# A change to a kernel

A Trainium2 kernel in raw Bass. Each change is traced through the code before it is run; then its result is given, and at the end why.

## The inputs

From the reference program:

~~~python
D_MODEL = 1024
BATCH = 1
SEQ = 256
DEPTH = 2
D_MIX = D_MODEL
N_GROUPS = 4
GROUP_WIDTH = D_MIX // N_GROUPS
HEAD_DIM = 64
N_HEADS_GROUP = GROUP_WIDTH // HEAD_DIM
CONF_KERNEL = 31
SHORT_KERNEL = 3
FFN_KERNEL = 3
D_FF = 2816
BLOCK_Q = 128
RET_CHUNK = 128
ROPE_BASE = 10000.0
NORM_EPS = 1e-6
N_IN_SLICES = 12
D_IN = N_IN_SLICES * GROUP_WIDTH
DEPTH_2 = 1
GRID_W = 64
CTX_LEN = 256
NH_M = 4
DQK_M = D_MODEL // 8
DV_M = D_MODEL // 4
MLSTM_CHUNK = 128
NH_D = 8
DH_D = D_MODEL // 16
Q_BLOCK = 128
N_EXPERTS = 32
TOP_K = 4
D_FF_2 = D_MODEL
SWIGLU_LIMIT = 7.0
SWIGLU_ALPHA = 1.702
EXPERT_BLOCK = 128
SPLIT_SIZES = (NH_M * DQK_M, NH_M * DQK_M, NH_M * DV_M, 4 * NH_M, NH_M * DV_M,
               NH_D * 2 * DH_D, NH_D * 2 * DH_D, NH_D * 2 * DH_D, D_MODEL, D_MODEL)
IN_COLS = sum(SPLIT_SIZES)
_drawn_inputs = setup_inputs
def setup_inputs(seed=0):
    out = dict(first_inputs(seed))
    for name, value in second_inputs(seed + 1).items():
        if name != "x":
            out[name + "_2"] = value
    return out
def setup_inputs(seed=0):
    import zlib
    import numpy as np
    out = dict(_drawn_inputs(seed))
    spreads = {}
    factors = {'conf_ln_b': 4.476,
     'ctx_2': 2.887,
     'ada_b_2': 4.112,
     'norm1_g_2': 8.0,
     'norm2_g_2': 6.953,
     'mlstm_gate_b_2': 2.72,
     'mlstm_norm_g_2': 8.0,
     'diff_lambda_2': 8.0,
     'diff_norm_g_2': 8.0,
     'router_b_2': 8.0,
     'exp_b1_2': 28.921,
     'exp_b2_2': 64.0,
     'final_norm_g_2': 8.979}
    for name, (base, spread) in spreads.items():
        noise = np.random.default_rng([zlib.crc32(name.encode()), seed]).standard_normal(out[name].shape)
        drawn = base * np.exp(spread * noise) if base else spread * noise
        out[name] = jnp.asarray(drawn.astype(out[name].dtype))
    for name, factor in factors.items():
        out[name] = (out[name] * factor).astype(out[name].dtype)
    return out
~~~

## The kernel

This version passes the check below. Parts that the changes do not touch are left out, as marked.

~~~python
from contextlib import ExitStack
import numpy as np
import concourse.bass as bass
from concourse import mybir
F32 = mybir.dt.float32
F32R = mybir.dt.float32r
ALU = mybir.AluOpType
ACT = mybir.ActivationFunctionType
AX = mybir.AxisListType.X
P = 128
T = 256
TT = T // P
D = 1024
KC = D // P
DEPTH = 2
GW = 256
HD = 64
NH = GW // HD
CONF_K = 31
SC_K = 3
# ... lines 21 to 27 left out
CAT_AT = XHAT_AT + 2 * 2048
HALF = 2048
TILE_ORDER = ((0, 0), (1, 0), (0, 1), (1, 1), (2, 0), (2, 1), (3, 0), (3, 1))
ROW_SLICES = (4, 5, 6, 7, 8)
# ... lines 32 to 71 left out
        decay.append(np.concatenate([diag, full, diag], axis=1) * SCALE)
# ... lines 73 to 112 left out
NHM, DQK, DV = 4, 128, 256
ST = 2 * TT
S = ST * P
NHD, DHD = 8, 64
N_EXP, TOP_K = 32, 4
CAP = 64
PAIRS = N_EXP // 2
# ... lines 120 to 130 left out
def shape_constants2():
# ... lines 132 to 142 left out
    first = (d % (2 * nf)) < nf
# ... lines 144 to 185 left out
B2_BANKS = [("CT", i, i) for i in range(4)] + [("XT", i, 4 + i) for i in range(4)]
# ... lines 187 to 202 left out
for _h in range(NHD):
# ... lines 204 to 207 left out
    B2_BANKS += [("O", _h, 5)]
for _g in (0, 1):
    B2_BANKS += ([("pa", 2, 4)] if _g else []) + [("pa", 2 * _g + 1, 7), ("pb", 2 * _g, 6), ("pb", 2 * _g + 1, 5)]
    B2_BANKS += [("BT", i, i) for i in range(4)] if _g == 0 else []
# ... lines 212 to 221 stand in the diff
PACKED_KINDS = [slot for slot in B2_SLOTS if slot[0] not in ("wa", "wb", "wo")]
def bank_rounds(items):
    used, where = [0] * 8, {}
    for kind, i, b in items:
# ... lines 226 to 232 left out
    if key in MOE_WHERE:
        b, n = MOE_WHERE[key]
        return b, l * MOE_FILLS[b] + (DEPTH * LAYER_FILLS[b] + B2_FILLS[b] + n)
    if key in B2_WHERE:
# ... lines 237 to 240 left out
def build_program(nc, w, out):
    with ExitStack() as ctx:
        def sb(name, n, p=P):
            return ctx.enter_context(nc.sbuf_tensor(name, [p, n], F32))
        def sem(name):
            return ctx.enter_context(nc.semaphore(name))
        psum = ctx.enter_context(nc.psum_tensor("psum", [P, 8, 512], F32))
# ... lines 248 to 271 left out
        ident, ones, suffix = cst("ident"), cst("ones"), cst("suffix")
# ... lines 273 to 387 left out
        b1_rows, b1_split = (f(CAT_AT + 2048, 2 * D) for f in (at, split_at))
# ... lines 389 to 394 left out
        xgT = at(mid, KC * P, KC, P)
        pick = at(mid + 1024, TT * P, TT, P)
        pick_gated = at(mid + 1280, TT * P, TT, P)
        spread_T = at(mid + 1536, T)
# ... lines 399 to 401 left out
        actT = at(low, KC * P, KC, P)
        pick_e = split_at(low + 1024, P)
        gT = at(low + 1152, T)
        out_sb = at(CAT_AT, D)
        routed_at = [SPARE]
        def routed(n, *shape):
            a = routed_at[0]
            routed_at[0] += n
            assert routed_at[0] <= SPARE + 1536
            return shaped(const[:, a:a + n], shape)
        n_wide = N_EXP + 4
        logits, others, exps = (routed(TT * n_wide, TT, n_wide) for _ in range(3))
# ... lines 414 to 420 stand in the diff
        small = sb("small", 672)
        small_at = [0]
        def tiny(n, *shape):
            a = small_at[0]
# ... lines 425 to 427 left out
        modT = tiny(64, 32, 2)
        scale1, shift1 = tiny(16, 2, KC), tiny(16, 2, KC)
        scale2 = tiny(KC)
# ... lines 431 to 447 left out
        evacuated = [sem(f"bank{b}_evacuated") for b in range(8)]
# ... lines 449 to 464 left out
        rq_ready, rk_ready, ret_var_ready, ret_std_ready, ret_ready = (
            sem(n) for n in ("rq_ready", "rk_ready", "ret_var_ready", "ret_std_ready", "ret_ready"))
        conf_ready, conf_sq_ready, conf_normed, conf_cat = (
            sem(n) for n in ("conf_conv_ready", "conf_sq_ready", "conf_normed", "conf_cat_ready"))
        sc_cat = sem("sc_cat_ready")
        tap_ready, silu_ready, ff_ready = (sem(n) for n in ("first_tap_ready", "silu_ready", "ff_ready"))
        out_stored = sem("out_stored")
# ... lines 472 to 475 left out
        (early_loaded, ctx_loaded, g_bias_loaded, norm_row_loaded, late_loaded, siluc_ready, scale1_ready, ctx_hat_ready,
         gate_abs_ready, gate_log_ready, gate_ready, cummax_ready, m_neg_ready, decay_exp_ready,
         h_ready, h_normed, lam_sum_ready, lam_exp_ready, qk_ready, row_max_ready, probs_ready,
         attn_ready, b_normed, y_ready) = (sem(n) for n in names)
        pairs_step, mask_ready, exp_ready, gates_ready, passes_ready = (
            sem(n) for n in ("pairs_step", "chosen_ready", "exp_ready", "expert_gates_ready", "passes_ready"))
        picks_ready, sig_ready, hidden_ready, combined, out_ready = (
            sem(n) for n in ("picks_ready", "glu_sigmoid_ready", "hidden_ready", "pair_combined", "out_ready"))
        expert_slot_free, b1_loaded, b2_loaded = sem("expert_slot_free"), sem("b1_rows_loaded"), sem("b2_rows_loaded")
        out_high_ready, out_split_ready = sem("w_out_high_ready"), sem("w_out_split_ready")
        cat_high_ready, cat_split_ready = sem("cat_high_ready"), sem("cat_split_ready")
        third_part_loaded = sem("third_slot_part_loaded")
# ... lines 488 to 496 stand in the diff
            b = i % 2 if i >= 16 else 0
            n = i + 1 if i < 16 else 16 * (b == 0) + (i - 16) // 2 + 1
            return cond_chunks[b], cond_loaded[b], 16 * n
        def bank_of(key):
            return earlier_fills(key, 0)[0]
        def fill(pe, key, l):
            b, n = earlier_fills(key, l)
            pe.wait_ge(evacuated[b], n + 1)
            return psum[:, b, :]
        def take(eng, key, l):
            b, n = earlier_fills(key, l)
            eng.wait_ge(filled[b], n + 1)
            return psum[:, b, :]
        def after_evacuation(eng, key, l):
            b, n = earlier_fills(key, l)
            eng.wait_ge(evacuated[b], n + 2)
# ... lines 513 to 515 left out
        def half_ready(eng, h, l):
            eng.wait_ge(half_loaded[h % RING], 16 * (l * LAYER_ROUNDS + (h // RING + 1)))
# ... lines 518 to 527 left out
        def unit_weights(n, v):
            slot, j = UNITS[n]
            kind, g = LAYER_SLOTS[slot]
            rows = kind == "in" and 2 * g + j // 2 in ROW_SLICES
            n_k = 1 if kind == "down" else 4 if rows else KC
# ... lines 533 to 612 left out
        def place_of(n, odd):
            return (n + 2 * odd) % PAIR_RING
        def expert_place(n, odd):
            s_ = place_of(n, odd)
            if s_ == 1:
# ... lines 618 to 629 stand in the diff
                pair(j + 1, j + 1, 0)
# ... lines 631 to 640 stand in the diff
        def load_mixer_rows(eng, l):
            eng.dma_start(mix_row[:, 0:D], w["norm_mix_post"][l:l + 1, :].partition_broadcast(P)).then_inc(mix_rows_loaded, 16)
            eng.dma_start(mix_row[:, D:], w["ret_norm_g"][l:l + 1, :].partition_broadcast(P)).then_inc(mix_rows_loaded, 16)
        def load_ffn_parameters(eng, l):
            eng.dma_start(cols[:, COL_FFN_PRE:N_COLS], w["cols"][l][:, COL_FFN_PRE:N_COLS]).then_inc(ffn_par_loaded, 16)
            eng.dma_start(ffn_row, w["norm_ffn_post"][l:l + 1, :].partition_broadcast(P)).then_inc(ffn_par_loaded, 16)
# ... lines 647 to 650 left out
        def _(sp):
# ... lines 652 to 676 left out
            def load_cond():
                i = n_cond[0]
                n_cond[0] += 1
                to, loaded, _ = cond_place(i)
# ... lines 681 to 688 left out
            for l in range(DEPTH):
                for n in range(len(LAYER_SLOTS)):
                    load_slot(l, n)
                    if l == 0 and n == 1:
# ... lines 693 to 695 left out
                        sp.dma_start(cond_work[:, 0:2 * D], w["c_rows"].partition_broadcast(P)).then_inc(c_loaded, 16)
# ... lines 697 to 709 left out
            def pair(it, j, odd, part=None):
                for n, (kind, q) in enumerate(PAIR_SLOTS):
                    src = w["exp_w1_2" if kind == "w1" else "exp_w2_2"][j, q]
                    to = expert_place(n, odd)
                    loaded = expert_loaded[place_of(n, odd)]
                    if part == "first" and n == 2:
                        sp.wait_ge(w_split, DEPTH * len(UNITS) + len(B2_UNITS) - 4)
                        sp.dma_start(to[:, 0:2 * HALF], src[:, 0:2 * HALF]).then_inc(third_part_loaded, 16)
                        sp.wait_ge(w_split, DEPTH * len(UNITS) + len(B2_UNITS))
# ... lines 719 to 738 stand in the diff
            for i in range(4):
                t, half = divmod(i, 2)
                cut = slice(512 * half, 512 * half + 512)
                sp.wait_ge(out_ready, i + 1)
                sp.dma_start(out[t * P:(t + 1) * P, cut], xhat[:, t, cut]).then_inc(out_stored, 16)
            sp.wait_ge(out_stored, 64)
        @block.gpsimd
        def _(pool):
# ... lines 747 to 750 left out
            for dst, src in ((flatten(gate_w), w["gate_w_2"]),
# ... lines 752 to 756 left out
                pool.dma_start(dst, src).then_inc(early_loaded, 16)
            pool.dma_start(ctx_row, w["ctx_2"].rearrange("b (t p) d -> p (b t) d", p=P)).then_inc(ctx_loaded, 16)
            for i, c0 in enumerate((2 * D, 5 * D)):
                pool.dma_start(g_rows[:, i, :], w["ada_b_2"][:, c0:c0 + D].partition_broadcast(P)).then_inc(g_bias_loaded, 16)
# ... lines 761 to 775 left out
        def _(act):
# ... lines 777 to 781 left out
            def flat(v):
                return v.rearrange("p a b -> p (a b)")
# ... lines 784 to 810 left out
            def evac(key, l, out_, in_, func=ACT.Copy, **kw):
                nc.scalar.activation(out_, in_, func, **kw).then_inc(evacuated[bank_of(key)], 1)
# ... lines 813 to 953 left out
            def second():
# ... lines 955 to 1094 left out
                                             scale=1.0 / D)
                evac(("R", 3), l, flat(xT[:, 6:8, :]), take(act, ("R", 3), l))
                evac(("LP", 0), l, logit_parts, take(act, ("LP", 0), l)[:, 0:T])
                act.wait_ge(mask_ready, 1)
# ... lines 1099 to 1121 stand in the diff
                        act.wait_ge(combined, 3 * PAIRS * n + (1 + t if half else 0))
                        i = 2 * t + half
                        step(nc.scalar.activation(xhat[:, t, 512 * half:512 * half + 512], psum[:, i, :], ACT.Square,
                                                  accum_out=half_sumsq[:, i:i + 1]), l)
# ... lines 1126 to 1136 left out
        def _(dve):
            n_step = [0]
            def step(ins, l, wait=True):
                n_step[0] += 1
                ins.then_inc(dve_step, 1)
                if wait:
# ... lines 1143 to 1191 left out
            def conditioning(i, v):
                chunk, loaded, n = cond_place(i)
# ... lines 1194 to 1220 left out
            def layer(l):
# ... lines 1222 to 1236 left out
                def conf_taps(lo, hi):
                    for k in range(lo, hi):
                        for c in (0, 1):
                            wk = cols[:, COL_CONF_W + 2 * k + c:COL_CONF_W + 2 * k + c + 1]
                            src = conf_pad[:, c, k:k + T]
# ... lines 1242 to 1298 left out
                for k in range(SC_K):
                    for c in (0, 1):
                        wk = cols[:, COL_SC_W + 2 * k + c:COL_SC_W + 2 * k + c + 1]
                        src = sc_pad[:, c, k:k + T]
                        if k == 0:
                            step(nc.vector.tensor_scalar(sc_c[:, c, :], src, wk, None, ALU.mult), l, wait=False)
                        else:
                            dve.wait_ge(dve_step, n_step[0] - 1)
                            step(nc.vector.scalar_tensor_tensor(out=sc_c[:, c, :], in0=src, scalar=wk,
                                                                in1=sc_c[:, c, :], op0=ALU.mult, op1=ALU.add),
                                 l, wait=k == SC_K - 1 and c == 1)
# ... lines 1310 to 1396 left out
            def second():
# ... lines 1398 to 1720 left out
                for t in range(TT):
                    ins = nc.vector.scalar_tensor_tensor(out=by_pair(pair_slot)[:, t], in0=pairs(b[:, t * N_EXP:(t + 1) * N_EXP]),
                                                         scalar=1.0, in1=pairs(chosen[:, t, :]), op0=ALU.add, op1=ALU.mult)
                    if t == 0:
                        step(ins, l, wait=False)
                ins.then_inc(evacuated[bank_of(("PC", 0))], 1)
                after_evacuation(dve, ("PC", 0), l)
                step(nc.vector.tensor_scalar(pair_slot, pair_slot, -1.0, None, ALU.add), l)
                def expert_gates():
                    dve.wait_ge(exp_ready, 1)
                    step(nc.vector.tensor_tensor(gate_row, exps[:, :, 0:N_EXP], chosen, ALU.mult), l)
                    step(nc.vector.tensor_reduce(gate_sum, gate_row, AX, ALU.add), l)
                    step(nc.vector.reciprocal(gate_inv, gate_sum), l)
                    nc.vector.tensor_tensor(gate_row, gate_row, gate_inv.unsqueeze(2).broadcast_to([P, TT, N_EXP]), ALU.mult
                                            ).then_inc(gates_ready, 1)
                    dve.wait_ge(gates_ready, 1)
                    for t in range(TT):
                        step(nc.vector.tensor_copy(by_pair(pair_gate)[:, t], pairs(gate_row[:, t, :])), l, wait=t == 1)
                def count_passes():
                    b = take(dve, ("CN", 0), l)
                    nc.vector.tensor_reduce(most, b[:, 0:N_EXP], AX, ALU.max).then_inc(evacuated[bank_of(("CN", 0))], 1)
                    after_evacuation(dve, ("CN", 0), l)
                    step(nc.vector.tensor_scalar(n_pass, most, float(CAP), 1.0, ALU.is_gt, ALU.add), l)
                    for k in range(2, T // CAP):
                        step(nc.vector.scalar_tensor_tensor(out=n_pass, in0=most, scalar=float(k * CAP), in1=n_pass,
# ... lines 1746 to 1751 stand in the diff
                        n_pair_step[0] += 1
# ... lines 1753 to 1774 stand in the diff
                        nc.vector.tensor_tensor(b2_rows[0:N_EXP, :], b2_rows[0:N_EXP, :], g_rows[0:N_EXP, 1, :], ALU.mult
                                                ).then_inc(b2_scaled, 1)
                        low_ = slice(N_EXP, 2 * N_EXP)
                        dve.wait_ge(b1_high_ready, 1)
                        nc.vector.tensor_tensor(b1_split[low_, :], b1_rows[low_, :], b1_high[low_, :], ALU.subtract
                                                ).then_inc(b1_split_ready, 1)
                    for n in (0, 1):
                        nc.vector.tensor_scalar(glu[n], take(dve, ("GLU", n), it), LIMIT, None, ALU.min
                                                ).then_inc(evacuated[bank_of(("GLU", n))], 1)
                        nc.vector.tensor_scalar(lin[n], take(dve, ("LIN", n), it), LIMIT, -LIMIT, ALU.min, ALU.max
                                                ).then_inc(evacuated[bank_of(("LIN", n))], 1)
                        after_evacuation(dve, ("LIN", n), it)
                        pair_step(nc.vector.scalar_tensor_tensor(out=lin[n], in0=lin[n], scalar=1.0, in1=glu[n],
                                                                 op0=ALU.add, op1=ALU.mult))
                        dve.wait_ge(sig_ready, 2 * it + (n + 1))
# ... lines 1790 to 1801 stand in the diff
                    for half in (0, 1):
                        cut = slice(512 * half, 512 * half + 512)
                        nc.vector.scalar_tensor_tensor(out=xhat[:, t, cut], in0=psum[:, 2 * t + half, :],
                                                       scalar=rinv[:, t:t + 1], in1=final_row[:, cut],
# ... lines 1806 to 1811 left out
        def _(pe):
            def mm(out_, lhsT, rhs, first=True, last=True):
                return nc.tensor.matmul(out_, lhsT, rhs, start=first, stop=last)
            def done(ins, key):
                ins.then_inc(filled[bank_of(key)], 1)
# ... lines 1817 to 1820 left out
            def transposed(key0, l, n, rows=xhat, wait=True):
# ... lines 1822 to 1834 left out
            def turn(key, l, t):
# ... lines 1836 to 1848 left out
            def diagonal_scores(key, l, keysT, queries, c):
                rows = [slice(HD * m, HD * m + HD) for m in (0, 1)]
# ... lines 1851 to 1855 left out
            def tokens_down(key, l, n, lhs, ks, first, last, free, banks=range(4)):
                wt = slot_ready(pe, n, l, 4)
# ... lines 1858 to 1866 left out
            def second():
# ... lines 1868 to 1884 left out
                def column_units_by_rows(b, kind, s):
                    units = []
                    for k in range(KC):
                        if k % 2 == 0:
                            pe.wait_ge(u_ready, k // 2 + 1)
                        for c in (0, 1):
                            if k == 0:
                                units.append(next_unit(kind, s, c))
                            for i, (a, v) in enumerate(PASSES):
                                ins = nc.tensor.matmul(b[:, c * T:(c + 1) * T], units[c][a][:, k, :], u_split[v][:, k, T:],
                                                       start=k + c + i == 0, stop=k == KC - 1 and i == 2,
                                                       skip_group_check=True)
# ... lines 1897 to 1942 left out
                def token_rows(key, s, tiles, second=None, within_first=None):
                    skip_slot(key, s)
                    for j in range(4):
# ... lines 1946 to 1948 left out
                        order = list(enumerate(tiles))
                        if j == 0 and within_first:
                            order = order[2:] + order[:2]
# ... lines 1952 to 2068 left out
                for h in range(NHD):
                    pe.wait_ge(qk_ready, h + 1)
                    for i in range(4):
                        t, m = divmod(i, 2)
                        b = fill(pe, ("S", 4 * h + i), l)
                        rows = slice(DHD * m, DHD * m + DHD)
# ... lines 2075 to 2154 left out
                pe.sem_inc(combined, 2)
                def start_sum(i):
                    t, n = divmod(i, 2)
                    fill(pe, ("YM", i), l)
                    sum_up(i, ident, x[:, t, 512 * n:512 * n + 512], True)
# ... lines 2160 to 2162 left out
                for kk in (0, 1):
                    for i in (2 * kk, 2 * kk + 1):
                        after_evacuation(pe, ("R", i), l)
                    for q in range(4):
# ... lines 2167 to 2172 stand in the diff
                for t in range(TT):
                    ins = mm(b[:, t * N_EXP:(t + 1) * N_EXP], logit_parts[:, t * P:(t + 1) * P], cst2("pick"))
                done(ins, ("L", 0))
                start_sum(2)
# ... lines 2177 to 2179 left out
                before = cst2("before")
                mm(b[:, 0:N_EXP], before, chosen[:, 0, :])
                mm(b[:, N_EXP:2 * N_EXP], ones, chosen[:, 0, :], True, False)
                done(mm(b[:, N_EXP:2 * N_EXP], before, chosen[:, 1, :], False, True), ("PC", 0))
# ... lines 2184 to 2206 stand in the diff
                            k = 4 * g + c
# ... lines 2208 to 2278 stand in the diff
                                              wt[xx](k, 512 * n, 512 * n + 512), q + k == 0, q + k == 4)
                                if xx and q and k == 3:
# ... lines 2281 to 2293 stand in the diff
                        if rows_of and k % 2 == 0:
                            after_evacuation(pe, (rows_of, k // 2), l)
                            after_evacuation(pe, (rows_of, 4 + k // 2), l)
                        for i, (a, v) in enumerate(PASSES):
                            ins = mm(b, wu[a][:, k, :], hT_split[:, v, k, :], k + i == 0, k == KC - 1 and i == 2)
                    return ins
                def project(s):
                    for i in (2 * s, 2 * s + 1):
                        b = fill(pe, ("s", i), l)
                        for j in (0, 1):
# ... lines 2304 to 2308 left out
                            else:
                                for c in (0, 1):
                                    for k in range(4):
                                        for q, (a, v) in enumerate(PASSES):
                                            ins = nc.tensor.matmul(
                                                b[:, c * T:(c + 1) * T], hT_split[:, v, 4 * j + k, c * P:(c + 1) * P],
                                                wu[a][:, k, :], start=j + c + k + q == 0, stop=j == 1 and k == 3 and q == 2,
                                                skip_group_check=True)
# ... lines 2317 to 2359 left out
                for c in (0, 1):
                    b = fill(pe, ("SB", c), l)
                    for h in (2 * c, 2 * c + 1):
                        pe.wait_ge(sb_attn, NH * l + h + 1)
                        rows = slice((h % 2) * HD, (h % 2 + 1) * HD)
# ... lines 2365 to 2410 left out
                for n in range(MIX_UNITS, len(UNITS) - 2):
# ... lines 2412 to 2415 left out
                    last = item_of_layer_unit(n) is not None
# ... lines 2417 to 2462 left out
    return np.ascontiguousarray(np.concatenate([chunks(inputs[n]) for n in names], axis=2))
def pack_cols2(inputs):
    ada = np.asarray(inputs["ada_b_2"])[0].reshape(6, D)[[0, 1, 3, 4]].reshape(-1)
    flat = np.concatenate([np.asarray(inputs["norm1_g_2"])[0], np.asarray(inputs["norm2_g_2"])[0], ada])
# ... lines 2467 to 2471 left out
def pack_columns(a, width):
# ... lines 2473 to 2475 left out
    n = len(lead)
    return np.ascontiguousarray(a.transpose(*range(n), n + 2, n + 1, n, n + 3)).reshape(*lead, -1, P, KC * width)
def pack_rows(a, n_k):
    a = np.asarray(a)
# ... lines 2480 to 2488 stand in the diff
def pack_weights(inputs):
    up = pack_columns(np.asarray(inputs["ffn_up"]), 256).reshape(DEPTH, 2, FFC // 2, P, HALF)
    w_in2 = np.asarray(inputs["w_in_2"])[0]
    by_slot = []
# ... lines 2493 to 2497 left out
    gates = w_in2[:, W_IN2_COLS["gates"]:W_IN2_COLS["gates"] + 16]
    return dict(
        w_in=pack_columns(inputs["w_in"], 256), ffn_up=np.ascontiguousarray(up.transpose(0, 2, 1, 3, 4)),
        w_out=pack_rows(inputs["w_out"], 2), ffn_down=pack_rows(inputs["ffn_down"], 2),
# ... lines 2502 to 2509 stand in the diff
    import concourse.bacc as bacc
    from concourse.bass_utils import run_bass_kernel_spmd
    nc = bacc.Bacc("TRN2", target_bir_lowering=False, num_devices=1, dynamic_dma_scratch_size=4096)
    arrays = {n: np.ascontiguousarray(a) for n, a in inputs.items() if n not in PACKED}
# ... lines 2514 to 2521 left out
~~~

## The check

Each version is built for the chip and then run in the instruction-level simulator with its race detector on. The run must end, and the outputs must be finite and agree with the reference within bounds. A version can fail by a data race, a semaphore race, a deadlock, NaN or inf, wrong values, a read of memory that it has not written, or a refusal by the build. The simulator fills memory that was never written with NaN and refuses most reads of bytes that still belong to an earlier tile. The race detector takes semaphore waits and drains, with what follows from them, as order. Queue order serves between TensorE's matmuls and transposes, except in the row-tile case below; on another engine it does not order a compute instruction's write after an earlier compute instruction's read, whatever the distance. It also counts as data races, when nothing orders them, two engines on one PSUM bank and 32-partition quadrant, reads included; two matmuls from different row tiles of one tiling mode into one bank and quadrant; and two Pool instructions in which different Q7 cores both read or both write the same 16 partitions, the cores being counted from each operand's start partition. A wait on an engine's compute instruction covers its earlier compute instructions. Most reads of SBUF or PSUM bytes last written under another tensor's name are refused, padding included.

## Change 1, to the kernel above

~~~diff
--- before.py
+++ after.py
@@ -212,10 +212,10 @@
     B2_BANKS += [("wa", 2 * _g, 0), ("wa", 2 * _g + 1, 1), ("wb", 2 * _g, 2), ("wb", 2 * _g + 1, 3)]
 B2_BANKS += [("LB", 0, 0)] + [("wo", i, 4 + i) for i in range(4)]
 B2_BANKS += [("R", i, i) for i in range(4)]
-B2_BANKS += [("LP", 0, 4), ("L", 0, 5), ("PC", 0, 6), ("CN", 0, 7), ("gT", 0, 0)]
+B2_BANKS += [("LP", 0, 4), ("L", 0, 5), ("PC", 0, 6), ("CN", 0, 7)]
 B2_BANKS += [("YM", i, i) for i in range(4)]
 MOE_BANKS = [("G", 0, 4), ("G", 1, 5), ("GLU", 0, 6), ("LIN", 0, 7), ("GLU", 1, 4), ("LIN", 1, 5),
-             ("ST", 0, 6), ("AT2", 0, 7), ("OUT", 0, 4), ("OUT", 1, 5), ("AT2", 1, 6)]
+             ("ST", 0, 6), ("AT2", 0, 7), ("OUT", 0, 6), ("OUT", 1, 7), ("AT2", 1, 4)]
 PAIR_SLOTS = [("w1", q) for q in range(4)] + [("w2", q) for q in range(2)]
 PLACE_OF_HALF = (8, 9, 10, 11, 7)
 PAIR_RING = 4
@@ -414,7 +414,8 @@
         top8 = routed(TT * 8, TT, 8)
         neg_top, gate_sum, gate_inv = routed(TT), routed(TT), routed(TT)
         chosen, gate_row = routed(TT * N_EXP, TT, N_EXP), routed(TT * N_EXP, TT, N_EXP)
-        pair_gate, pair_slot = routed(TT * N_EXP), routed(TT * N_EXP)
+        pair_gate, padded_slot = routed(TT * N_EXP), routed(TT * N_EXP + 4)
+        pair_slot = padded_slot[:, 0:TT * N_EXP]
         most, n_pass = routed(1), routed(1)
         logit_bias, router_scaled = routed(N_EXP), routed(KC * N_EXP, KC, N_EXP)
         passes = ctx.enter_context(nc.sbuf_tensor("passes", [P, 1], mybir.dt.int32))
@@ -488,9 +489,11 @@
         b1_high_ready, b1_split_ready = sem("b1_high_ready"), sem("b1_split_ready")
         L2 = DEPTH
         x_half_ready, router_ready = sem("x_half_ready"), sem("router_ready")
-        b2_scaled, last_rows_loaded = sem("b2_scaled"), {(n, k): sem(f"last_slot{n}_row{k}_loaded") for n in (3, 4, 5) for k in range((1, 3, 3)[n - 3])}
+        b2_scaled, first_pick_ready = sem("b2_scaled"), sem("first_pick_ready")
+        last_half_loaded, last_rows_loaded = sem("last_slot4_half_loaded"), [sem(f"last_slot5_row{k}_loaded") for k in range(3)]
         u_high_ready, u_ready = sem("u_high_ready"), sem("u_ready")
-        first_half_free, first_half_loaded = sem("first_half_slot_free"), sem("first_half_slot_loaded")
+        first_rows_free, first_rows_loaded = sem("first_slots_rows_free"), sem("first_slots_rows_loaded")
+        first_pair_half_loaded = sem("first_pair_last_half_loaded")
         ab_high_ready, y_high_ready, y_split_ready = sem("ab_high_ready"), sem("y_high_ready"), sem("y_split_ready")
         cond_loaded, cond_done = [sem(f"cond_chunk{b}_loaded") for b in (0, 1)], sem("cond_chunk_done")
         def cond_place(i):
@@ -618,12 +621,14 @@
                 return fourth_slot
             at = 4 * HALF * {0: 0, 2: 2, 3: 1}[s_]
             return slots[:, at:at + 4 * HALF]
-        def expert_slot(pe, it, odd, n, n_k, wait=True):
+        def expert_slot(pe, it, odd, n, wait=True):
             if wait:
                 pe.wait_ge(expert_loaded[place_of(n, odd)], 24 * it + (16 * ((n + 6 * odd) // PAIR_RING + 1) - 24 * odd))
-            rows = expert_place(n, odd).rearrange("p (x k n) -> p x k n", x=2, k=n_k)
-            return [lambda k, c0, c1, xx=xx: rows[:, xx, k, c0:c1] for xx in (0, 1)]
-        def over_pairs(eng, pair):
+            rows = expert_place(n, odd).rearrange("p (k x n) -> p k x n", x=2, k=4)
+            return [lambda k, c0, c1, xx=xx: rows[:, k, xx, c0:c1] for xx in (0, 1)]
+        def over_pairs(eng, pair, begin=None):
+            if begin:
+                begin(0, 0, "first")
             pair(0, 0, 0, "first")
             with eng.Fori(1, PAIRS - 1, 2) as j:
                 pair(j, j, 1)
@@ -631,10 +636,15 @@
             pair(PAIRS - 1, PAIRS - 1, 1, "last")
             eng.wait_ge(passes_ready, 1)
             n = eng.value_load(passes[0:1, 0:1], min_val=1, max_val=T // CAP)
-            with eng.If(n > 1), eng.Fori(1, n) as r:
-                with eng.Fori(0, PAIRS - 1, 2) as j:
-                    pair(r * PAIRS + j, j, 0)
-                    pair(r * PAIRS + j + 1, j + 1, 1)
+            with eng.If(n > 1):
+                if begin:
+                    begin(PAIRS, 0)
+                with eng.Fori(1, n) as r:
+                    with eng.Fori(0, PAIRS - 2, 2) as j:
+                        pair(r * PAIRS + j, j, 0)
+                        pair(r * PAIRS + j + 1, j + 1, 1)
+                    pair(r * PAIRS + (PAIRS - 2), PAIRS - 2, 0)
+                    pair(r * PAIRS + (PAIRS - 1), PAIRS - 1, 1, "turn")
             return n
         def load_mixer_columns(eng, l):
             eng.dma_start(cols[:, 0:COL_FFN_PRE], w["cols"][l][:, 0:COL_FFN_PRE]).then_inc(mix_cols_loaded, 16)
@@ -719,20 +729,28 @@
                         sp.dma_start(to[:, 2 * HALF:], src[:, 2 * HALF:]).then_inc(loaded, 16)
                         continue
                     elif part == "first" and n == 4:
-                        to, src = (v.rearrange("p (x h n) -> p x h n", x=2, h=2) for v in (to, src))
-                        sp.wait_ge(first_half_free, 1)
-                        sp.dma_start(to[:, :, 0, :], src[:, :, 0, :]).then_inc(first_half_loaded, 16)
+                        rows = lambda k: slice(2 * D * k, 2 * D * (k + 1))
+                        for k in range(3):
+                            sp.wait_ge(first_rows_free, k + 1)
+                            sp.dma_start(to[:, rows(k)], src[:, rows(k)]).then_inc(first_rows_loaded, 16)
                         sp.wait_ge(expert_slot_free, 6 * it + (n + 1))
-                        sp.dma_start(to[:, :, 1, :], src[:, :, 1, :]).then_inc(loaded, 16)
+                        sp.dma_start(to[:, rows(3)], src[:, rows(3)]).then_inc(loaded, 16)
+                        continue
+                    elif part == "first" and n == 5:
+                        sp.wait_ge(first_rows_free, 4)
+                        sp.dma_start(to[:, 0:2 * HALF], src[:, 0:2 * HALF]).then_inc(first_pair_half_loaded, 16)
+                        sp.wait_ge(expert_slot_free, 6 * it + (n + 1))
+                        sp.dma_start(to[:, 2 * HALF:], src[:, 2 * HALF:]).then_inc(loaded, 16)
                         continue
                     else:
                         sp.wait_ge(expert_slot_free, 6 * it + (n + 1))
-                    if part == "last" and n >= 3:
-                        n_k = 2 if n == 3 else 4
-                        to, src = (v.rearrange("p (x k n) -> p x k n", x=2, k=n_k) for v in (to, src))
-                        for k in range(n_k):
-                            sp.dma_start(to[:, :, k, :], src[:, :, k, :]
-                                         ).then_inc(last_rows_loaded[n, k] if k < n_k - 1 else loaded, 16)
+                    if part == "last" and n == 4:
+                        sp.dma_start(to[:, 0:2 * HALF], src[:, 0:2 * HALF]).then_inc(last_half_loaded, 16)
+                        sp.dma_start(to[:, 2 * HALF:], src[:, 2 * HALF:]).then_inc(loaded, 16)
+                    elif part == "last" and n == 5:
+                        for k in range(4):
+                            rows = slice(2 * D * k, 2 * D * (k + 1))
+                            sp.dma_start(to[:, rows], src[:, rows]).then_inc(last_rows_loaded[k] if k < 3 else loaded, 16)
                     else:
                         sp.dma_start(to, src).then_inc(loaded, 16)
             over_pairs(sp, pair)
@@ -1099,23 +1117,31 @@
                 for t in range(TT):
                     ins = nc.scalar.activation(exps[:, t, 0:N_EXP], logits[:, t, 0:N_EXP], ACT.Exp, bias=neg_top[:, t:t + 1])
                 ins.then_inc(exp_ready, 1)
-                def pair(it, j, odd, part=None):
+                def gathered(it):
                     b = take(act, ("G", 0), it)
                     for k in range(4):
                         ins = nc.scalar.activation(xgT[:, k, :], b[:, k * P:(k + 1) * P], ACT.Identity,
                                                    scale=scale2[:, k:k + 1], bias=modT[:, 2 * KC + k, 0:1])
                     ins.then_inc(evacuated[bank_of(("G", 0))], 1)
+                def begin(it, j, part=None):
+                    gathered(it)
+                def pair(it, j, odd, part=None):
                     if part == "first":
-                        evac(("gT", 0), l, gT[0:N_EXP, :], take(act, ("gT", 0), l)[0:N_EXP, 0:T])
                         act.wait_ge(b1_loaded, 32)
                         nc.scalar.activation(b1_high[N_EXP:2 * N_EXP, :], b1_rows[N_EXP:2 * N_EXP, :], ACT.Copy).then_inc(b1_high_ready, 1)
                         nc.scalar.activation(b1_split[0:N_EXP, :], b1_rows[0:N_EXP, :], ACT.Copy).then_inc(b1_split_ready, 1)
                     for n in (0, 1):
                         after_evacuation(act, ("GLU", n), it)
                         nc.scalar.activation(sig[n], glu[n], ACT.Sigmoid, scale=ALPHA).then_inc(sig_ready, 1)
-                    evac(("ST", 0), it, spread_T, take(act, ("ST", 0), it)[:, 0:T])
-                    evac(("AT2", 0), it, flat(actT[:, 0:4, :]), take(act, ("AT2", 0), it))
-                n = over_pairs(act, pair)
+                        if n == 0:
+                            b = take(act, ("ST", 0), it)
+                            if part == "first":
+                                nc.scalar.activation(gT[0:N_EXP, :], b[0:N_EXP, T:2 * T], ACT.Copy)
+                            evac(("ST", 0), it, spread_T, b[:, 0:T])
+                            evac(("AT2", 0), it, flat(actT[:, 0:4, :]), take(act, ("AT2", 0), it))
+                    if part != "last":
+                        gathered(it + 1)
+                n = over_pairs(act, pair, begin)
                 load_root_table()
                 for half in (0, 1):
                     for t in range(TT):
@@ -1746,6 +1772,21 @@
                                                             op0=ALU.is_gt, op1=ALU.add), l)
                     nc.vector.tensor_copy(passes[:, :], n_pass).then_inc(passes_ready, 1)
                 slots4 = iota.unsqueeze(1).broadcast_to([P, 4, CAP])
+                to_slots = lambda v: v.rearrange("p t (x s) -> p (t x) s", x=2)
+                def chosen_rows(four):
+                    return nc.vector.tensor_tensor(to_slots(pick), slots4, four.unsqueeze(2).broadcast_to([P, 4, CAP]), ALU.is_equal)
+                def gathered(it):
+                    b = take(dve, ("G", 1), it)
+                    for k in range(4):
+                        ins = nc.vector.tensor_scalar(xgT[:, 4 + k, :], b[:, k * P:(k + 1) * P], scale2[:, 4 + k:5 + k],
+                                                      modT[:, 2 * KC + 4 + k, 0:1], ALU.mult, ALU.add)
+                    ins.then_inc(evacuated[bank_of(("G", 1))], 1)
+                def begin(it, j, part=None):
+                    chosen_rows(pair_slot[:, 4 * j:4 * j + 4]).then_inc(first_pick_ready, 1)
+                    dve.wait_ge(first_pick_ready, 1 if part == "first" else 2)
+                    if part == "first":
+                        expert_gates()
+                    gathered(it)
                 def pair(it, j, odd, part=None):
                     n_pair_step = [0]
                     def pair_step(ins):
@@ -1753,22 +1794,18 @@
                         ins.then_inc(pairs_step, 1)
                         dve.wait_ge(pairs_step, 5 * it + n_pair_step[0])
                     four = pair_slot[:, bass.ds(4 * j, 4)]
-                    to_slots = lambda v: v.rearrange("p t (x s) -> p (t x) s", x=2)
-                    pair_step(nc.vector.tensor_tensor(to_slots(pick), slots4, four.unsqueeze(2).broadcast_to([P, 4, CAP]),
-                                                      ALU.is_equal))
-                    if part == "first":
-                        expert_gates()
                     nc.vector.tensor_copy(pick_e.rearrange("p (x s) -> p x s", x=2),
                                           cst2("pick")[:, bass.ds(2 * j, 2)].unsqueeze(2).broadcast_to([P, 2, CAP]))
                     pair_step(nc.vector.tensor_scalar(four, four, -float(CAP), None, ALU.add))
                     nc.vector.tensor_tensor(to_slots(pick_gated), to_slots(pick),
                                             pair_gate[:, bass.ds(4 * j, 4)].unsqueeze(2).broadcast_to([P, 4, CAP]),
                                             ALU.mult).then_inc(picks_ready, 1)
-                    b = take(dve, ("G", 1), it)
-                    for k in range(4):
-                        ins = nc.vector.tensor_scalar(xgT[:, 4 + k, :], b[:, k * P:(k + 1) * P], scale2[:, 4 + k:5 + k],
-                                                      modT[:, 2 * KC + 4 + k, 0:1], ALU.mult, ALU.add)
-                    ins.then_inc(evacuated[bank_of(("G", 1))], 1)
+                    if part == "last":
+                        n_pair_step[0] += 1
+                        dve.sem_inc(pairs_step, 1)
+                    else:
+                        dve.wait_ge(picks_ready, it + 1)
+                        pair_step(chosen_rows(pair_slot[:, 0:4] if part == "turn" else padded_slot[:, bass.ds(4 * j + 4, 4)]))
                     if part == "first":
                         count_passes()
                         dve.wait_ge(b2_loaded, 16)
@@ -1790,12 +1827,14 @@
                         nc.vector.tensor_tensor(act_[n], lin[n], sig[n], ALU.mult).then_inc(hidden_ready, 1)
                     nc.vector.tensor_copy(flatten(actT[:, 4:8, :]), take(dve, ("AT2", 1), it)
                                           ).then_inc(evacuated[bank_of(("AT2", 1))], 1)
+                    if part != "last":
+                        gathered(it + 1)
                     for n in (0, 1):
                         cut = slice(512 * n, 512 * n + 512)
                         nc.vector.tensor_tensor(out_sb[:, cut], take(dve, ("OUT", n), it), g_rows[:, 1, cut], ALU.mult
                                                 ).then_inc(evacuated[bank_of(("OUT", n))], 1)
                     dve.sem_inc(pairs_step, 1)
-                n = over_pairs(dve, pair)
+                n = over_pairs(dve, pair, begin)
                 dve.wait_ge(combined, 3 * PAIRS * n + 2)
                 for t in range(TT):
                     inverse_rms(8 * L2 + t + 5, t)
@@ -2167,6 +2206,7 @@
                         k = 4 * kk + q
                         ins = mm(b[32 * q:32 * q + 32, 0:T], router_scaled[:, k, :], xT[:, k, :], kk == 0, kk == 1)
                 done(ins, ("LP", 0))
+                start_sum(0)
                 start_sum(1)
                 after_evacuation(pe, ("LP", 0), l)
                 b = fill(pe, ("L", 0), l)
@@ -2184,23 +2224,15 @@
                 b = fill(pe, ("CN", 0), l)
                 mm(b[:, 0:N_EXP], ones, chosen[:, 0, :], True, False)
                 done(mm(b[:, 0:N_EXP], ones, chosen[:, 1, :], False, True), ("CN", 0))
-                def expert_gates_turned():
-                    pe.wait_ge(gates_ready, 1)
-                    b = fill(pe, ("gT", 0), l)
-                    for t in range(TT):
-                        ins = nc.tensor.transpose(b[0:N_EXP, t * P:(t + 1) * P], gate_row[:, t, :], ident)
-                    done(ins, ("gT", 0))
-                def add_biases():
-                    after_evacuation(pe, ("gT", 0), l)
+                def add_biases(sums):
                     pe.wait_ge(b2_scaled, 1)
-                    for i in range(4):
+                    for i in sums:
                         t, n = divmod(i, 2)
                         sum_up(i, gT[0:N_EXP, t * P:(t + 1) * P], b2_rows[0:N_EXP, 512 * n:512 * n + 512])
                 def part_mm(b, xx, lhs, rhs, first=False, last=False):
                     rows = slice(CAP * xx, CAP * (xx + 1))
                     return nc.tensor.matmul(b[rows, :], lhs[:, rows], rhs, start=first, stop=last, skip_group_check=True)
-                def pair(it, j, odd, part=None):
-                    pe.wait_ge(pairs_step, 5 * it + 1)
+                def gather(it):
                     for g in (0, 1):
                         b = fill(pe, ("G", g), it)
                         for c in range(4):
@@ -2208,71 +2240,80 @@
                             for t in range(TT):
                                 ins = mm(b[:, c * P:(c + 1) * P], xhat[:, t, k * P:(k + 1) * P], pick[:, t, :], t == 0, t == 1)
                         done(ins, ("G", g))
-                    banks = [("GLU", 0, 0), ("LIN", 0, D), ("GLU", 1, 512), ("LIN", 1, D + 512)]
-                    after_evacuation(pe, ("G", 0), it)
-                    for q in range(4):
-                        if q == 2:
-                            after_evacuation(pe, ("G", 1), it)
-                        by_rows = q == 3 and part == "last"
-                        wt = expert_slot(pe, it, odd, q, 2, not by_rows)
-                        if part == "first" and q == 2:
-                            pe.wait_ge(third_part_loaded, 16)
-                        order = ([(k, i) for k in (0, 1) for i in range(4)] if q < 3 or by_rows else
-                                 [(k, i) for i in range(4) for k in (0, 1)])
-                        for k, i in order:
-                            if by_rows and i == 0:
-                                pe.wait_ge(last_rows_loaded[q, k], 16) if k == 0 else expert_slot(pe, it, odd, q, 2)
-                            key, n, c0 = banks[i]
-                            end_of_bank = q == 3 and k == 1
-                            if q + k == 0:
-                                fill(pe, (key, n), it)
-                            for xx in (0, 1):
-                                ins = part_mm(psum[:, bank_of((key, n)), :], xx, xgT[:, 2 * q + k, :],
-                                              wt[xx](k, c0, c0 + 512), q + k == 0, end_of_bank)
-                                if xx and end_of_bank:
-                                    done(ins, (key, n))
-                                elif xx and (k, i) == (1, 3):
-                                    ins.then_inc(expert_slot_free, 1)
-                                elif part == "first" and xx and (q, k, i) == (0, 0, 3):
-                                    ins.then_inc(first_half_free, 1)
-                        if q == 0 and part == "first":
-                            expert_gates_turned()
-                        if q == 2:
-                            pe.wait_ge(picks_ready, it + 1)
-                            if part == "first":
-                                pe.wait_ge(b1_split_ready, 2)
-                            for key, n, c0 in banks:
-                                nc.tensor.matmul(psum[:, bank_of((key, n)), :], pick_e[0:2 * N_EXP, :],
-                                                 b1_split[0:2 * N_EXP, c0:c0 + 512], start=False, stop=False, skip_group_check=True)
-                    b = fill(pe, ("ST", 0), it)
-                    nc.tensor.transpose(b[:, 0:P], pick_gated[:, 0, :], ident).then_inc(expert_slot_free, 1)
-                    done(nc.tensor.transpose(b[:, P:T], pick_gated[:, 1, :], ident), ("ST", 0))
-                    if part == "first":
-                        start_sum(0)
-                        add_biases()
+                def begin(it, j, part=None):
+                    pe.wait_ge(first_pick_ready, 1 if part == "first" else 2)
+                    gather(it)
+                def pair(it, j, odd, part=None):
                     def hidden_transposed(n):
                         pe.wait_ge(hidden_ready, 2 * it + (n + 1))
                         b = fill(pe, ("AT2", n), it)
                         for c in range(4):
                             ins = nc.tensor.transpose(b[:, c * P:(c + 1) * P], act_[n][:, c * P:(c + 1) * P], ident)
                         done(ins, ("AT2", n))
-                    hidden_transposed(0)
+                    def gather_next():
+                        pe.wait_ge(pairs_step, 5 * it + 2)
+                        gather(it + 1)
+                    after_evacuation(pe, ("G", 0), it)
+                    for q in range(4):
+                        n, kh = divmod(q, 2)
+                        banks = [("GLU", n), ("LIN", n)]
+                        if q == 1:
+                            after_evacuation(pe, ("G", 1), it)
+                        wt = expert_slot(pe, it, odd, q)
+                        if part == "first" and q == 2:
+                            pe.wait_ge(third_part_loaded, 16)
+                        for k in range(4):
+                            for i, key in enumerate(banks):
+                                if kh + k == 0:
+                                    fill(pe, key, it)
+                                for xx in (0, 1):
+                                    ins = part_mm(psum[:, bank_of(key), :], xx, xgT[:, 4 * kh + k, :],
+                                                  wt[xx](k, 512 * i, 512 * i + 512), kh + k == 0)
+                                    if xx and (k, i) == (3, 1):
+                                        ins.then_inc(expert_slot_free, 1)
+                                    elif part == "first" and xx and i and (q, k) in ((0, 0), (0, 1), (0, 2), (1, 1)):
+                                        ins.then_inc(first_rows_free, 1)
+                        if kh == 1:
+                            if n == 0:
+                                pe.wait_ge(picks_ready, it + 1)
+                                if part == "first":
+                                    pe.wait_ge(b1_split_ready, 2)
+                            for key, c0 in zip(banks, (512 * n, D + 512 * n)):
+                                done(nc.tensor.matmul(psum[:, bank_of(key), :], pick_e[0:2 * N_EXP, :],
+                                                      b1_split[0:2 * N_EXP, c0:c0 + 512], start=False, stop=True,
+                                                      skip_group_check=True), key)
+                        if q == 2:
+                            b = fill(pe, ("ST", 0), it)
+                            for t in range(TT):
+                                ins = nc.tensor.transpose(b[:, t * P:(t + 1) * P], pick_gated[:, t, :], ident)
+                            if part == "first":
+                                pe.wait_ge(gates_ready, 1)
+                                for t in range(TT):
+                                    ins = nc.tensor.transpose(b[0:N_EXP, T + t * P:T + (t + 1) * P], gate_row[:, t, :], ident)
+                            done(ins, ("ST", 0))
+                            hidden_transposed(0)
+                        if part == "last" and q < 2:
+                            add_biases((2 * q, 2 * q + 1))
                     after_evacuation(pe, ("AT2", 0), it)
                     for n in (0, 1):
                         fill(pe, ("OUT", n), it)
                     for q in (0, 1):
-                        by_rows = part == "last"
-                        wt = expert_slot(pe, it, odd, 4 + q, 4, not by_rows)
-                        if part == "first" and q == 0:
-                            pe.wait_ge(first_half_loaded, 16)
+                        by_rows = q == 1 and part == "last"
+                        if part == "last" and q == 0:
+                            pe.wait_ge(last_half_loaded, 16)
+                        if part == "first":
+                            pe.wait_ge(first_pair_half_loaded, 16) if q else pe.wait_ge(first_rows_loaded, 48)
+                        wt = expert_slot(pe, it, odd, 4 + q, not by_rows and (part, q) != ("last", 0))
                         if q:
                             after_evacuation(pe, ("AT2", 1), it)
                         order = ([(k, n) for k in range(4) for n in (0, 1)] if q == 0 or by_rows else
                                  [(k, n) for n in (0, 1) for k in range(4)])
                         for k, n in order:
                             if by_rows and n == 0:
-                                pe.wait_ge(last_rows_loaded[4 + q, k], 16) if k < 3 else expert_slot(pe, it, odd, 4 + q, 4)
-                            if (q, k, n) == (0, 2, 0):
+                                pe.wait_ge(last_rows_loaded[k], 16) if k < 3 else expert_slot(pe, it, odd, 5)
+                            if part == "last" and (q, k, n) == (0, 2, 0):
+                                expert_slot(pe, it, odd, 4)
+                            if (q, k, n) == (0, 3, 0):
                                 hidden_transposed(1)
                             for xx in (0, 1):
                                 ins = part_mm(psum[:, bank_of(("OUT", n)), :], xx, actT[:, 4 * q + k, :],
@@ -2281,13 +2322,15 @@
                                     done(ins, ("OUT", n))
                                 elif xx and (k, n) == (3, 1):
                                     ins.then_inc(expert_slot_free, 1)
+                        if part != "last" and q == (part == "first"):
+                            gather_next()
                     after_evacuation(pe, ("ST", 0), it)
                     for n in (0, 1):
                         after_evacuation(pe, ("OUT", n), it)
                         for t in range(TT):
                             ins = sum_up(2 * t + n, spread_T[:, t * P:(t + 1) * P], out_sb[:, 512 * n:512 * n + 512])
                             ins.then_inc(combined if n + t else expert_slot_free, 1)
-                over_pairs(pe, pair)
+                over_pairs(pe, pair, begin)
             def layer(l):
                 def column_unit(b, wu, rows_of=None):
                     for k in range(KC):
@@ -2480,9 +2523,12 @@
     lead, n = a.shape[:-2], a.ndim - 2
     a = a.reshape(*lead, -1, n_k, P, a.shape[-1])
     return np.ascontiguousarray(a.transpose(*range(n), n, n + 2, n + 1, n + 3)).reshape(*lead, -1, P, n_k * a.shape[-1])
-def pack_pairs(a):
-    a = a.reshape(PAIRS, 2, -1, P, 2 * HALF)
-    return np.ascontiguousarray(a.transpose(0, 2, 3, 1, 4)).reshape(PAIRS, -1, P, 4 * HALF)
+def pack_first(a):
+    a = np.asarray(a)[0].reshape(PAIRS, 2, 2, 4, P, 2, 2, 512)
+    return np.ascontiguousarray(a.transpose(0, 6, 2, 4, 3, 1, 5, 7)).reshape(PAIRS, 4, P, 4 * HALF)
+def pack_second(a):
+    a = np.asarray(a)[0].reshape(PAIRS, 2, 2, 4, P, D)
+    return np.ascontiguousarray(a.transpose(0, 2, 4, 3, 1, 5)).reshape(PAIRS, 2, P, 4 * HALF)
 def pack_row_halves(a):
     a = np.asarray(a).reshape(2, 4, P, -1, 512)
     return np.ascontiguousarray(a.transpose(3, 0, 2, 1, 4)).reshape(-1, 2, P, 4 * 512)
@@ -2502,8 +2548,8 @@
         w_in_2=np.stack(by_slot), gate_w_2=pack_columns(gates, 16)[0], ada_wT_2=pack_conditioning(inputs["ada_w_2"]),
         w_branch_a_2=pack_columns(inputs["w_branch_a_2"], 256).reshape(2, 2, P, HALF),
         w_branch_b_2=pack_columns(inputs["w_branch_b_2"], 256).reshape(2, 2, P, HALF),
-        w_out_2=pack_row_halves(inputs["w_out_2"]), exp_w1_2=pack_pairs(pack_rows(inputs["exp_w1_2"], 2)[0]),
-        exp_w2_2=pack_pairs(pack_rows(inputs["exp_w2_2"], 4)[0]))
+        w_out_2=pack_row_halves(inputs["w_out_2"]), exp_w1_2=pack_first(inputs["exp_w1_2"]),
+        exp_w2_2=pack_second(inputs["exp_w2_2"]))
 PACKED = ("norm_mix_pre", "norm_ffn_pre", "conf_dw_w", "conf_dw_b", "conf_ln_g", "conf_ln_b", "sc_conv_w", "ffn_conv_w",
           "c_2", "c_ctx_2", "ada_w_2", "norm1_g_2", "norm2_g_2")
 def kernel(**inputs):
~~~

### Trace

1. Hunks in order.
- Bank table: ("gT",0,0) goes; OUT moves to banks 6 and 7, AT2 1 to bank 4.
- `padded_slot`, 68 columns, with `pair_slot` its first 64.
- Semaphores: `first_pick_ready`, `first_rows_*`, `first_pair_half_loaded`, `last_half_loaded`, three row semaphores.
- `expert_slot` layout becomes (k x n); `over_pairs` gains `begin` and "turn".
- SP: partial loads of slots 4 and 5, first and last pair.
- ACT: `gathered` leads by one pair; gT is copied from bank 6.
- DVE: pick for the next pair is made inside the current one.
- PE: `start_sum(0)` early, biases in the last pair, gather ahead, new order.
- Packers `pack_first`, `pack_second`.

2. Banks per trip, in table order: bank 4 G0, GLU1, AT2_1; bank 5 G1, LIN1; bank 6 GLU0, ST, OUT0; bank 7 LIN0, AT2_0, OUT1. PE issues gather(it), GLU0/LIN0 (q 0,1), GLU1/LIN1 at q=2, then ST, AT2_0, then q=3, OUT0, OUT1, AT2_1 inside OUT, then G(it+1). Each bank sees its fills in table order, and every `fill` waits for the previous evacuation. Two engines increment one evacuated semaphore, but each increment is gated by the next fill, so the waits stay unambiguous.

3. Bank 0: does losing gT upset YM 0? Its round follows R 0. `start_sum(0)` comes after the loop with `after_evacuation(pe, ("R", i), l)` for all four i, so its fill is met. It reads x[:, 0, 0:512] where `start_sum(1)` already reads x[:, 0, 512:1024]. MoE uses no bank 0.

4. pairs_step: a normal trip gives subtract (1), chosen_rows (2), two GLU steps (3, 4), end sem_inc (5). The last trip replaces the second by `dve.sem_inc(pairs_step, 1)` after the first was waited for. Total is five either way. PE waits 5*it + 2 only when part is not "last", which is chosen_rows' own increment.

5. Indices: does `padded_slot[:, bass.ds(4 * j + 4, 4)]` reach the unwritten columns 64:68? The first loop has j = 1,3..13 and calls j+1 up to 14: columns 60:64. The last call skips it. Later passes run 0..13, then 14 (60:64), then 15 with "turn", reading 0:4. Columns 64:68 are never read at run time. Values: pair j+1's slots are read before its own subtraction of CAP; at "turn" and at begin(PAIRS, 0), columns 0:4 have had this pass's subtraction. Correct.

6. pick hazards. chosen_rows for it+1 overwrites `pick`; readers are PE's gather(it) and pick_gated. DVE took G1(it) in `gathered(it)`, PE's later bank, and `dve.wait_ge(picks_ready, it + 1)` covers pick_gated. After "last", begin(PAIRS) writes pick after later waited DVE steps. pick_gated(it+1) against the ST transposes(it): DVE has taken AT2_1(it), which PE issues later. pick_e against the two bias matmuls: DVE has taken GLU1 and LIN1.

7. xgT: ACT writes chunks 0:4 and DVE 4:8 of it+1 after G(it+1) is filled, which PE does after q=3 of it. PE reads chunks 0:4 after evacuation of G0 and 4:8 from q=1 after G1. For n=1 (q=2,3) both hold already.

8. Cycles. The first pair: LIN0 needs CN evacuated by count_passes, which DVE reaches after `gathered(0)`, whose banks PE filled before. hidden_transposed(0) after q=2 needs act_[0]: GLU0 and LIN0 are done after q=1, ACT's sigmoid 0 precedes its wait for ST. ACT waits AT2_0 before sigmoid 1, and PE supplies it before q=3. DVE reads G1(it+1) before OUT: on a middle trip PE gathers after OUT q=0; on the first trip after q=1; both precede PE's wait on OUT evacuation. Fill G0(it+1) needs AT2_1 evacuated, which DVE does before `gathered`. No cycle. The last pair makes no gather on PE, ACT or DVE; "turn" makes one on all three.

9. gT: gate transposes go to bank 6 rows 0:32, columns 256:512, after gates_ready. ACT copies them before the ST evacuation, whose increment covers that copy. PE passes that wait in trip 0, long before add_biases in trip 15. That runs once, sums (0,1) then (2,3). It needs b2_rows and gT intact until then; b2_rows' placement is in left-out lines, as are those of glu, lin, sig and act_. No printed writer touches b2_rows after its scaling.

10. Accumulation: GLU/LIN start at kh+k = 0 for each xx; the two outputs take partitions 0:64 and 64:128, separate quadrants. The Trainium skill's PSUM page makes start clear bits by bank and quadrant, so neither clears the other. The bias matmul has start=False and closes the group. OUT starts at q+k = 0 and stops at 4.

11. Slot frees: q = 0..3 give four at (3,1), OUT q=0 gives one, the first final sum gives one: six, as SP's 6*it assumes. Partial frees come at (0,0), (0,1), (0,2), (1,1). Slot 4 of pair 0 lies at place 0; row k is columns 2048k..2048(k+1), all read before free k+1. Slot 5 at place 1 takes rows 0,1 (0:4096) after (1,1). The fourth rows follow expert_slot_free 5 and 6.

12. Loads: three row DMAs share one semaphore; PE waits the full 48. The DMA page warns about partial sums, but 48 is all three. expert_loaded at place 0 stands at 32 after slot 4's last row. Last pair, slot 4: global index 94, place 2, 24 loads, 384; the formula gives 360 + 48 - 24 = 384. Rows 0,1 wait last_half_loaded, and rows 2,3 follow `expert_slot(pe, it, odd, 4)` at (0,2,0). Slot 5 waits per row.

13. Packing: w1 reshapes to pair, x, kh, k, P, glu/lin, half, 512 and transposes to pair, half, kh, P, k, x, glu/lin, 512. That gives q = 2n + kh and column 512*i, matching `divmod(q, 2)` and xgT[4*kh+k]. w2 becomes pair, q, P, k, x, D, matching actT[4*q+k]. Shapes of the DRAM arrays are unchanged.

14. End: sums give combined three per pair, so 3*PAIRS*n + 2 stands. A surplus gather after the final "turn" reads xhat before PE's last sums, which ACT waits on before overwriting xhat. Routed space rises by four columns, far below 1536.

15. Weighing: no printed line fails. The riskiest new access is the overwrite of pick while the current pair runs, closed by `take(dve, ("G", 1), it)` and the picks_ready wait. Remaining doubt is aliasing in left-out lines, now that act_[0] is written while xgT is still in use. Forecast: the version should pass.

Verdict before the run: it passes the check (chance of passing: 82 in 100).

### Result

The version passed the check. It also gave the right result on a Trainium2 chip.

## Why change 1 passed

A near version failed with a semaphore race:

~~~text
SemaphoreRace: PE (I-13611) waits for semaphore $224 first_slots_rows_loaded >= 48, which can be met by SP (I-456) (incremented it to 16), SP (I-458) (incremented it to 32), SP (I-460) (incremented it to 48) and also by SP (I-458) (incremented it to 32), SP (I-460) (incremented it to 48), SP (I-464) (incremented it to 64): on hardware the wait may pass after either.
~~~

From that version to this one:

~~~diff
--- before.py
+++ after.py
@@ -494,4 +494,5 @@
         u_high_ready, u_ready = sem("u_high_ready"), sem("u_ready")
         first_rows_free, first_rows_loaded = sem("first_slots_rows_free"), sem("first_slots_rows_loaded")
+        first_pair_half_loaded = sem("first_pair_last_half_loaded")
         ab_high_ready, y_high_ready, y_split_ready = sem("ab_high_ready"), sem("y_high_ready"), sem("y_split_ready")
         cond_loaded, cond_done = [sem(f"cond_chunk{b}_loaded") for b in (0, 1)], sem("cond_chunk_done")
@@ -738,5 +739,5 @@
                     elif part == "first" and n == 5:
                         sp.wait_ge(first_rows_free, 4)
-                        sp.dma_start(to[:, 0:2 * HALF], src[:, 0:2 * HALF]).then_inc(first_rows_loaded, 16)
+                        sp.dma_start(to[:, 0:2 * HALF], src[:, 0:2 * HALF]).then_inc(first_pair_half_loaded, 16)
                         sp.wait_ge(expert_slot_free, 6 * it + (n + 1))
                         sp.dma_start(to[:, 2 * HALF:], src[:, 2 * HALF:]).then_inc(loaded, 16)
@@ -2302,5 +2303,5 @@
                             pe.wait_ge(last_half_loaded, 16)
                         if part == "first":
-                            pe.wait_ge(first_rows_loaded, 48 + 16 * q)
+                            pe.wait_ge(first_pair_half_loaded, 16) if q else pe.wait_ge(first_rows_loaded, 48)
                         wt = expert_slot(pe, it, odd, 4 + q, not by_rows and (part, q) != ("last", 0))
                         if q:
~~~

The easiest place to break was the first pair's early loading. SP issues three row DMAs of slot 4, each adding 16 to `first_rows_loaded`, and then a half of slot 5. PE must know that all three rows have landed before it reads them, and it waits for 48.

In the near version the slot 5 half also incremented `first_rows_loaded`. Four DMAs could then be in flight on one semaphore, and 48 could come from 16+16+16 of the rows or from the last two rows plus the half. The message names exactly these sets: I-456, I-458, I-460 against I-458, I-460, I-464. SP's `sp.wait_ge(first_rows_free, 4)` before the half only orders it after PE's reads of the slot 1 rows that the half overwrites; it does not wait for the row DMAs.

In this version the half increments `first_pair_half_loaded`, and PE waits on it for 16 at q = 1. Only three increments of 16 now exist on `first_rows_loaded`, so 48 is their full sum and no other set can meet it.

The rule is in the message and in the Trainium skill's DMA page: DMAs in flight together need not complete in issue order, each counts its engines separately, and a semaphore that they share, below their full total, does not say which transfer landed.

The trace in hindsight. Step 12 decided it: "48 is all three", with slot 5's half on its own semaphore. Its list of the split did not say that the half's separate semaphore is what makes 48 unambiguous, though the three-DMA total is right. Recounted: 24 loads at place 2 up to slot 4 of the last pair, 360 + 48 - 24 = 384, pairs_step 5 a trip, six slot frees a trip, columns 60:64 at most read. Step 3's "MoE uses no bank 0" holds for the fills in `MOE_BANKS` only, since the pair sums accumulate in banks 0 to 3. Steps 9 and 15 left the places of `b2_rows`, `act_`, `glu` and `sig` open on left-out lines; the simulator pass settles them for the check's run, and the chip run gave the right result. Repeat passes after the first, with "turn", are not shown to have run.

To carry over. When a load is split into several DMAs with a wait between issues, check for each semaphore that every wait below its final total cannot be met with a later DMA's increments, unless these are ordered after the wait or after the increments that it counts; without such an order only the full sum of all DMAs in flight on it is safe.
